# A change to a kernel

A Trainium2 kernel in raw Bass. Each change is traced through the code before it is run; then its result is given, and at the end why.

## The inputs

From the reference program:

~~~python
D_MODEL = 1024
BATCH = 1
SEQ = 256
DEPTH = 2
GRID_W = 64
CTX_LEN = 256
D_FF = ((8 * D_MODEL // 3 + 255) // 256) * 256
HALF_STEP = 0.5
N_MOD = 9
RMS_EPS = 1e-6
NEG_INF = -1e30
CONV_CH = D_MODEL // 4
CONV_K = 3
POOL_CH = D_MODEL // 4
POOL_WINDOWS = (2, 4, 8, 16)
POOL_GROUP = POOL_CH // 4
NA_HEAD_DIM = 64
NA_CH = D_MODEL // 2
NA_HEADS = NA_CH // NA_HEAD_DIM
NA_KH_MAX = 8
NA_KW = 16
NA_QC = 16
NA_KB = NA_QC + NA_KW - 1
D_MIX = CONV_CH + POOL_CH + NA_CH
OFF_B = CONV_CH
OFF_C = 2 * CONV_CH
OFF_P = 3 * CONV_CH
OFF_Q = 3 * CONV_CH + POOL_CH
OFF_K = OFF_Q + NA_CH
OFF_V = OFF_K + NA_CH
D_IN = OFF_V + NA_CH
DEPTH_2 = 1
D_MIX_2 = D_MODEL
RET_HEADS = 4
RET_DK = 128
RET_DV = 128
RET_CHUNK = 128
NSA_HEADS = 8
NSA_KV_GROUPS = 2
NSA_HPG = NSA_HEADS // NSA_KV_GROUPS
NSA_DH = 64
CMP_LEN = 32
CMP_STRIDE = 16
CMP_HID = 256
SEL_BLOCK = 64
SEL_TOPN = 16
WINDOW = 512
Q_BLOCK = 128
FORCED_SCORE = 1e9
ROPE_THETA = 10000.0
PEER_HEADS = 8
PEER_NKEYS = 128
def setup_inputs(seed=0):
    out = dict(first_inputs(seed))
    for name, value in second_inputs(seed + 1).items():
        if name != "x":
            out[name + "_2"] = value
    return out
def setup_inputs(seed=0):
    import zlib
    import numpy as np
    out = dict(_drawn_inputs(seed))
    spreads = {}
    factors = {'b_mod': 3.187,
     'norm_g': 4.059,
     'rpb': 8.0,
     'b_ada_2': 3.094,
     'g_norm_mix_2': 7.786,
     'pe_cmp_k_2': 8.0,
     'pe_cmp_v_2': 7.004,
     'w_cmp_k1_2': 3.443,
     'b_cmp_k1_2': 8.0,
     'w_cmp_k2_2': 3.182,
     'b_cmp_v1_2': 41.377,
     'g_norm_ffn_2': 6.626,
     'g_norm_final_2': 7.736}
    for name, (base, spread) in spreads.items():
        noise = np.random.default_rng([zlib.crc32(name.encode()), seed]).standard_normal(out[name].shape)
        drawn = base * np.exp(spread * noise) if base else spread * noise
        out[name] = __import__('jax').numpy.asarray(drawn.astype(out[name].dtype))
    for name, factor in factors.items():
        out[name] = (out[name] * factor).astype(out[name].dtype)
    return out
~~~

## The kernel

This version passes the check below. Parts that the changes do not touch are left out, as marked.

~~~python
from contextlib import ExitStack
import numpy as np
import concourse.bass as bass
from concourse import mybir
F32 = mybir.dt.float32
F32R = mybir.dt.float32r
U32 = mybir.dt.uint32
ALU = mybir.AluOpType
ACT = mybir.ActivationFunctionType
AX = mybir.AxisListType.X
P = 128
D = 1024
KT = D // P
S = 256
# ... lines 15 to 31 left out
CH_B, CH_C, CH_POOL, CH_Q, CH_K = 2, 4, 6, 8, 12
NA_H, DH = 8, 64
GRID = 64
BIAS_ROWS = 6
R_Q, R_K, N_Q, N_KC, N_KS, N_KW, N_VC, R_G = 0, 4, 8, 12, 13, 14, 15, 16
# ... lines 37 to 39 left out
NSA_H, NSA_G = 8, 2
CMP_LEN, CMP_STRIDE = 32, 16
NCB = (S - CMP_LEN) // CMP_STRIDE + 1
PH, TOPK, NK = 8, 16, 128
# ... lines 44 to 46 left out
    at = 0
# ... lines 48 to 57 left out
    at = 0
# ... lines 59 to 66 left out
        self.sem, self.base = sem, base
    def at(self, n):
        return n + self.base
class Signal:
    def __init__(self, ctx, nc, name):
        self.sem = ctx.enter_context(nc.semaphore(name))
        self.base = 0
    def at(self, n):
        return n + self.base
    def passed(self, n):
        self.base += n
    def take(self, n):
        span = Span(self.sem, self.base)
        self.base += n
        return span
class Stream:
    def __init__(self, ctx, nc, segments):
        self.nc, self.segments = nc, segments
        self.ring = ctx.enter_context(nc.sbuf_tensor("weight_ring", [P, NS, UNIT], F32))
        self.hi = ctx.enter_context(nc.sbuf_tensor("weight_hi", [P, 2, UNIT], F32R))
        self.lo = ctx.enter_context(nc.sbuf_tensor("weight_lo", [P, 2, UNIT], F32R))
# ... lines 88 to 91 left out
        self.total = sum(n for _, n in segments)
        self.g0 = 0
    def take(self, n):
        view = Units(self, self.g0)
        self.g0 += n
        return view
# ... lines 98 to 121 left out
    def chunk(self, pe, c, j, out, x, n=KT, ready=None, before=0):
        for i in range(2):
            w_hi, w_lo = self.half(pe, c, j, i)
            for kt in range(KT // 2 * i, min(KT // 2 * (i + 1), n)):
# ... lines 126 to 128 left out
                last = product(self.nc, out, [((w_hi[:, b], w_lo[:, b]), x(kt))], start=(kt == 0), stop=(kt == n - 1))
            last.then_inc(self.used, 1)
    def load(self, eng, lo, hi):
        hi = min(hi, self.total)
# ... lines 133 to 150 left out
class Units(Stream):
    def __init__(self, stream, g0):
        self.nc, self.segments, self.total, self.g0 = stream.nc, stream.segments, stream.total, g0
        self.ring, self.hi, self.lo = stream.ring, stream.hi, stream.lo
        self.loaded, self.rounded, self.split, self.used = stream.loaded, stream.rounded, stream.split, stream.used
    def pair(self, pe, outs, x, ready):
        nc = self.nc
        for kt in range(KT):
# ... lines 159 to 163 left out
            for j in range(2):
                last = product(nc, outs[j], [((w[j][0][:, b], w[j][1][:, b]), x(kt))], start=(kt == 0), stop=(kt == KT - 1))
# ... lines 166 to 168 left out
def product(nc, out, pairs, start=True, stop=True):
# ... lines 170 to 182 left out
class Chip:
    def __init__(self, ctx, nc, dram):
        def sb(name, shape, dt=F32):
            return ctx.enter_context(nc.sbuf_tensor(name, shape, dt))
# ... lines 187 to 189 left out
        self.bank = [ctx.enter_context(nc.psum_tensor(f"bank{b}", [P, 512], F32)) for b in range(8)]
# ... lines 191 to 208 left out
        self.evicted, self.biased, self.x2_there = sig("evicted"), sig("biased"), sig("x2_there")
# ... lines 210 to 212 left out
        self.product, self.copied, self.added = sig("product"), sig("copied"), sig("added")
# ... lines 214 to 230 left out
        self.scored, self.scores_read, self.maxed = sig("scored"), sig("scores_read"), sig("maxed")
        self.exped, self.probs, self.turned = sig("exped"), sig("probs"), sig("turned")
        self.moved, self.mixed = sig("moved"), sig("mixed")
    def keep_warm(self, pe, bank, n):
        for _ in range(n):
            self.nc.tensor.matmul(self.bank[bank][:, 0:P], self.ones[:, :], self.ident[:, :], start=True, stop=True)
    def col(self, name, at=0, n=None):
        lo, size = COLS[name]
        return self.cols[:, lo + at:lo + (size if n is None else at + n)]
    def take(self, ctx, width, words):
        sb = lambda name, shape, dt: ctx.enter_context(self.nc.sbuf_tensor(f"{name}_{width}", shape, dt))
        self.hi, self.lo = sb("operand_hi", [P, KT, width], F32R), sb("operand_lo", [P, KT, width], F32R)
        self.arena, self.words = sb("arena", [P, words], F32), words
    def take_more(self, ctx, name, words=0, **more):
        sb = lambda n, shape, dt: ctx.enter_context(self.nc.sbuf_tensor(f"{n}_{name}", shape, dt))
# ... lines 246 to 249 left out
    def part(self, at, *shape):
        n = int(np.prod(shape))
        if at < self.words:
            assert at + n <= self.words
            flat = self.arena[:, at:at + n]
        else:
            flat = self.extension[:, at - self.words:at - self.words + n]
        if len(shape) == 1:
            return flat
        if len(shape) == 2:
            return flat.rearrange("p (a b) -> p a b", b=shape[1])
        return flat.rearrange("p (a b c) -> p a b c", b=shape[1], c=shape[2])
A_X, A_H, A_RSTD = 0, 4096, 8192
A_Y = A_H
A_WORDS = A_RSTD + 1024
A_U = A_WORDS
A_V = A_U + 8192
# ... lines 267 to 273 stand in the diff
A_GATE = A_ACC + 2 * 1024
A_FFN = A_GATE + 2 * T2 - A_WORDS
def in_order(eng, signal, instruction):
    signal.passed(1)
    instruction.then_inc(signal.sem, 1)
    eng.wait_ge(signal.sem, signal.base)
class OldNorm:
    def __init__(self, chip, x, h, root, rstd, gain, shift, groups, width, split=True):
        self.chip, self.x, self.h, self.root, self.rstd = chip, x, h, root, rstd
        self.gain, self.shift, self.groups, self.t = gain, shift, groups, width
        self.split = split
    def scalar(self, act):
# ... lines 286 to 289 left out
        for kt in range(KT):
# ... lines 291 to 296 left out
        for kt in range(KT):
# ... lines 298 to 305 left out
        for kt in range(KT):
# ... lines 307 to 314 left out
        for kt in range(KT):
# ... lines 316 to 325 left out
        for kt in range(KT):
# ... lines 327 to 329 left out
        for kt in range(KT):
# ... lines 331 to 346 left out
class Norm:
    def __init__(self, chip, x, h, gain, shift, groups, after=None, first=0, spare=3, adds=KT - 2):
        self.chip, self.x, self.h, self.gain, self.shift = chip, x, h, gain, shift
        self.groups, self.width, self.after, self.first, self.spare = groups, groups[-1][1], after, first, spare
        self.hi, self.lo = chip.hi, chip.lo
# ... lines 352 to 354 left out
        self.squared, self.summed = chip.squared.take(KT), chip.summed.take(1)
        self.gathered = chip.gathered.take(0 if self.by_sums else adds)
        self.rooted, self.inverted, self.rstd_there = chip.rooted.take(1), chip.inverted.take(1), chip.rstd_there.take(1)
        n = KT * len(groups)
        self.scaled, self.h_ready, self.split_in = chip.scaled.take(n), chip.h_ready.take(n), chip.split_in.take(KT)
        self.blocks = self.width // P
    def warm(self, act):
        at = self.warm_at
# ... lines 363 to 376 left out
        for kt in (range(KT) if self.by_sums else (0, KT - 1)):
# ... lines 378 to 411 left out
        lo, hi = self.groups[g]
# ... lines 413 to 418 left out
        for kt in range(KT):
# ... lines 420 to 425 left out
        lo, hi = self.groups[g]
# ... lines 427 to 433 left out
        for kt in range(KT):
# ... lines 435 to 439 left out
class DoubleNorm(Norm):
    def __init__(self, chip, x, h, after, first, final_gain):
# ... lines 442 to 444 left out
        self.ratio = chip.ratio.take(1)
        self.x2_there = chip.x2_there.take(KT)
# ... lines 447 to 489 left out
class Start:
    def __init__(self, chip, stream, norm):
        self.chip, self.norm = chip, norm
# ... lines 493 to 497 left out
        self.table, self.loaded_x, self.silued = chip.table.take(16), chip.loaded_x.take(16), chip.silued.take(1)
        self.first_summed, self.copied, self.turned = chip.first_summed.take(self.n), chip.copied.take(self.n), chip.turned.take(self.n)
    def sync(self, sp):
        chip, d = self.chip, self.chip.dram
# ... lines 502 to 506 left out
        chip, nc, d = self.chip, self.chip.nc, self.chip.dram
# ... lines 508 to 520 left out
    def tensor(self, pe):
        chip, nc = self.chip, self.chip.nc
        def turn(l):
            pe.wait_ge(self.copied.sem, self.copied.at(l + 1))
# ... lines 525 to 531 left out
        for l in range(self.n):
            pe.wait_ge(chip.mod_first[l % self.slots].sem, 16 * (l // self.slots + 1))
            if l >= 2:
                pe.wait_ge(self.copied.sem, self.copied.at(l - 1))
# ... lines 536 to 544 left out
    def scalar(self, act):
        chip, nc = self.chip, self.chip.nc
# ... lines 547 to 552 left out
        for kt in range(KT):
            self.norm.square(act, kt)
        self.norm.root(act)
        for l in range(self.n):
# ... lines 557 to 559 left out
            nc.scalar.activation(self.sums[0:2, l % 2, :], chip.bank[l % 2][0:2, 0:256], ACT.Copy)\
                .then_inc(self.copied.sem, 1)
# ... lines 562 to 564 left out
        chip, nc = self.chip, self.chip.nc
# ... lines 566 to 576 left out
class Modulation:
    def __init__(self, chip, first, n, groups, early=0):
        self.chip, self.first, self.n, self.groups, self.early = chip, first, n // 2, groups, early
# ... lines 580 to 583 left out
        self.hi, self.lo = chip.extra["mod_hi"], chip.extra["mod_lo"]
        self.loaded = [s.take(32 * (self.n // 2)) for s in chip.mod_loaded]
        self.stepped = chip.mod_step.take(self.steps * self.n)
        self.rounded, self.halved, self.summed = (s.take(self.n) for s in (chip.mod_rounded, chip.mod_split, chip.mod_summed))
# ... lines 588 to 594 left out
    def gpsimd(self, pool):
        c, nc = self.chip, self.chip.nc
        def take(i, j):
            d = 2 * i + j
            pool.wait_ge(self.rounded.sem, self.rounded.at(d + 1))
            if d:
                pool.wait_ge(self.summed.sem, self.summed.at(d))
            n = 512 * self.groups
            nc.gpsimd.tensor_tensor(self.lo[:, 0:n], self.flat(j), self.hi[:, 0:n].bitcast(F32), ALU.subtract)\
                .then_inc(self.halved.sem, 1)
        for i in range(self.n // 2 - 1):
            for j in range(2):
                pool.wait_ge(self.stepped.sem, self.stepped.at(self.steps * (2 * i + j + 1)))
                self.load(pool, i + 1, j)
                take(i, j)
        for j in range(2):
            take(self.n // 2 - 1, j)
# ... lines 612 to 621 left out
        for kt in (2 * quarter, 2 * quarter + 1):
# ... lines 623 to 688 left out
def norm1(chip, layer, i, width, after=None, first=0, spare=3):
# ... lines 690 to 695 left out
    part = ([P, max(HIDDEN), T2], F32R)
    mod = ([P, 1024], F32R)
    chip.take_more(ctx, name, A_FFN, hidden_hi=part, hidden_lo=part, mod_hi=mod, mod_lo=mod)
class Ffn:
    def __init__(self, chip, stream, layer, which, norm, work=None, finish=None, gate_first=False, mixed_in=None):
        self.chip, self.layer, self.which, self.norm, self.t = chip, layer, which, norm, norm.width
        self.work, self.finish, self.gate_first, self.mixed_in = work, finish, gate_first, mixed_in
        self.x = chip.part(A_X, KT, T2)
        self.hi, self.lo = chip.hi, chip.lo
        self.hid_hi, self.hid_lo = chip.extra["hidden_hi"], chip.extra["hidden_lo"]
        self.gate_buf = chip.part(A_GATE, 2, T2)
        self.units = stream.take(FFN_UNITS)
        self.ffn_step, self.silu_done, self.gated = chip.ffn_step.take(2 * FT), chip.silu_done.take(FT), chip.gated.take(FT)
        self.added = chip.added.take(3 * KT)
# ... lines 710 to 724 left out
        chip, units, work, t = self.chip, self.units, self.work, self.t
# ... lines 726 to 757 left out
        chip, nc, units, work, t = self.chip, self.chip.nc, self.units, self.work, self.t
# ... lines 759 to 787 left out
        chip, nc, units, work, t = self.chip, self.chip.nc, self.units, self.work, self.t
# ... lines 789 to 830 left out
class MixIn:
    def __init__(self, chip, stream, layer, last, norm, ffn):
        self.chip, self.layer, self.last, self.norm, self.ffn = chip, layer, last, norm, ffn
        self.hi, self.lo = chip.hi, chip.lo
        self.u, self.v = chip.part(A_U, 16, T2), chip.part(A_V, 4, 512)
        self.bias = chip.part(A_BIAS, NA_H * BIAS_ROWS * GRID)
        self.width = [S if last and n < CH_K else T2 for n in range(16)]
        self.units = stream.take(20)
        self.table, self.evicted, self.biased = chip.table.take(48), chip.evicted.take(20), chip.biased.take(1)
    def sync(self, sp):
        chip, d = self.chip, self.chip.dram
# ... lines 842 to 848 left out
    def gpsimd(self, pool):
        chip, nc = self.chip, self.chip.nc
        pool.wait_ge(self.table.sem, self.table.at(48))
        pool.wait_ge(self.evicted.sem, self.evicted.at(4))
        for half in range(2):
            b = self.bias[half * GRID:(half + 1) * GRID, :].rearrange("p (r k) -> p r k", k=GRID)
            lo, hi = b[:, :, 0:GRID - 16], b[:, :, 16:GRID]
            in_order(pool, chip.pool_step, nc.gpsimd.affine_select(
                out=lo, in_=lo, compare_op=ALU.is_ge, fill=NEG, base=8,
                pattern=[[0, NA_H * BIAS_ROWS], [1, GRID - 16]], channel_multiplier=-1))
            last = nc.gpsimd.affine_select(
                out=hi, in_=hi, compare_op=ALU.is_ge, fill=NEG, base=7 - 16,
                pattern=[[0, NA_H * BIAS_ROWS], [-1, GRID - 16]], channel_multiplier=1)
# ... lines 862 to 865 left out
    def tensor(self, pe):
        chip, nc, units, hi, lo = self.chip, self.chip.nc, self.units, self.hi, self.lo
# ... lines 868 to 878 left out
        for n in range(4):
            for i in range(2):
                w = units.half(pe, 0, 16 + n, i)
                for tt in range(4):
                    q, kt = slice(tt * P, (tt + 1) * P), 2 * n + i
                    mm = product(nc, chip.bank[4 + tt][:, :], [((hi[:, kt, q], lo[:, kt, q]), w)],
                                 start=(kt == 0), stop=(kt == KT - 1))
                mm.then_inc(units.used, 1)
    def scalar(self, act):
        chip, nc, units = self.chip, self.chip.nc, self.units
# ... lines 889 to 896 left out
        for n in range(4):
            units.round(act, 0, 18 + n)
        act.wait_ge(units.used, units.used_at(19))
        for tt in range(4):
            nc.scalar.activation(self.v[:, tt, :], chip.bank[4 + tt][:, :], ACT.Copy).then_inc(self.evicted.sem, 1)
    def vector(self, dve):
        self.norm.invert(dve)
        self.norm.operands(dve)
        for n in range(20):
            self.units.subtract(dve, 0, n + 2)
class Mix:
    def __init__(self, chip, layer, last, mix_in):
# ... lines 909 to 929 stand in the diff
        chip, nc, layer, u, y, ng, t = self.chip, self.chip.nc, self.layer, self.u, self.y, self.ng, self.t
        eng = nc.gpsimd
        step = lambda ins: in_order(pool, chip.pool_step, ins)
        z, acc, tmp = self.z, self.acc, self.tmp
        evicted = self.mix_in.evicted
        step(eng.memset(z, 0.0))
        pool.wait_ge(evicted.sem, evicted.at(CH_POOL + 2))
        for b in range(2):
            uu = lambda n: u[:, n + b, 0:t].rearrange("p (g s) -> p g s", s=S)
            w = lambda k: chip.col("conv_w", (layer * 3 + k) * 2 + b, 1)
            step(eng.tensor_tensor(z[:, :, 1:S + 1], uu(CH_C), uu(0), ALU.mult))
            step(eng.tensor_scalar(acc, z[:, :, 0:S], w(0), None, ALU.mult))
# ... lines 942 to 946 left out
        for b in range(2):
# ... lines 948 to 952 left out
            for n in range(2 + 2 * b):
                gap, at = 1 << n, (2 << n) - 1
                step(eng.tensor_tensor(dst[:, :, at:wide], src[:, :, at:wide], src[:, :, at - gap:wide - gap], ALU.add))
                src, dst = dst, src
                if n >= 2 * b:
                    half, lo = n - 2 * b, 8 + gap - 1
                    q = slice(64 * half, 64 * half + 64)
                    inv = chip.extra["pool_inv"][q, b, :].unsqueeze(1).to_broadcast([64, ng, S])
                    step(eng.tensor_tensor(out[q, :, :], src[q, :, lo:lo + S], inv, ALU.mult))
            step(eng.tensor_tensor(out, out, vv, ALU.subtract))
        eng.sem_inc(self.mixed.sem, 1)
    def tensor(self, pe):
# ... lines 965 to 979 stand in the diff
            if w >= 2:
                pe.wait_ge(self.copied.sem, self.copied.at(w - 1))
            for kt in range((keys(g)[1] - keys(g)[0]) // P):
                mm = nc.tensor.transpose(chip.bank[2 + w % 2][:, kt * P:(kt + 1) * P],
# ... lines 984 to 1011 stand in the diff
                                  start=True, stop=True)
        mm.then_inc(self.product.sem, 1)
    def scalar(self, act):
        chip, nc, items, keys = self.chip, self.chip.nc, self.items, self.keys
        y, sc, pt, t = self.y, self.sc, self.pt, self.t
        def exps(w):
            g, h, qt = items[w]
            n = keys(g)[1] - keys(g)[0]
            act.wait_ge(self.maxed.sem, self.maxed.at(w + 1))
            nc.scalar.activation(sc[:, w % 4, 0:n], sc[:, w % 4, 0:n], ACT.Exp, bias=chip.nmax[:, w % 4:w % 4 + 1],
                                 accum_out=chip.rsum[:, w % 4:w % 4 + 1]).then_inc(self.exped.sem, 1)
# ... lines 1023 to 1040 stand in the diff
        for w in range(len(items)):
# ... lines 1042 to 1051 stand in the diff
    def vector(self, dve):
        chip, nc, items, keys = self.chip, self.chip.nc, self.items, self.keys
        sc, bias = self.sc, self.bias
# ... lines 1055 to 1061 stand in the diff
            if g == 0:
                r0 = (2 - 2 * qt) * GRID
                nc.vector.scalar_tensor_tensor(s[:, 0:S], bank[:, 0:S], 0.125, bias[:, h, r0:r0 + S], ALU.mult, ALU.add)
                nc.vector.tensor_scalar(s[:, S:T2], bank[:, S:T2], 0.125, None, ALU.mult)\
                    .then_inc(self.scores_read.sem, 1)
            else:
                nc.vector.tensor_scalar(s[:, 0:n], bank[:, 0:n], 0.125, None, ALU.mult)\
                    .then_inc(self.scores_read.sem, 1)
            dve.wait_ge(self.scores_read.sem, self.scores_read.at(w + 1))
            nc.vector.tensor_reduce(chip.nmax[:, w % 4:w % 4 + 1], s[:, 0:n], AX.X, ALU.max, negate=True)\
                .then_inc(self.maxed.sem, 1)
        def normalise(w):
            g, h, qt = items[w]
            n = keys(g)[1] - keys(g)[0]
# ... lines 1076 to 1078 left out
            nc.vector.tensor_scalar(sc[:, w % 4, 0:n], sc[:, w % 4, 0:n], r, None, ALU.mult).then_inc(self.probs.sem, 1)
# ... lines 1080 to 1086 left out
class AddProduct:
    def __init__(self, chip, stream, x, y, gate, groups, mix=None):
        self.chip, self.x, self.y, self.gate, self.groups, self.mix = chip, x, y, gate, groups, mix
        self.hi, self.lo, self.t = chip.hi, chip.lo, groups[-1][1]
        self.units = stream.take(KT)
        self.copied, self.split_in, self.added = chip.copied.take(KT), chip.split_in.take(KT), chip.added.take(KT)
# ... lines 1093 to 1098 left out
        chip, units, t = self.chip, self.units, self.t
# ... lines 1100 to 1105 left out
    def scalar(self, act):
# ... lines 1107 to 1109 left out
        for kt in range(KT):
            nc.scalar.activation(self.hi[:, kt, 0:t], self.y[:, kt, 0:t], ACT.Copy).then_inc(self.copied.sem, 1)
# ... lines 1112 to 1117 left out
    def vector(self, dve):
        chip, nc, units, t = self.chip, self.chip.nc, self.units, self.t
        for kt in range(KT):
            dve.wait_ge(self.copied.sem, self.copied.at(kt + 1))
# ... lines 1122 to 1144 left out
B_SC, B_PTS, B_PTC = B_HID + 128, B_HID + 128 + 2048, B_HID + 128 + 2048 + 1536
# ... lines 1146 to 1155 left out
class Proj:
    def __init__(self, chip, stream, norm):
        self.chip, self.norm = chip, norm
        norm.hi, norm.lo = self.hi, self.lo = chip.hi, chip.lo
# ... lines 1160 to 1164 left out
        self.units = stream.take(28)
        self.table, self.evicted = chip.table.take(80), chip.evicted.take(N_PROJ // 2)
# ... lines 1167 to 1177 left out
    def tensor(self, pe):
        chip, nc, units, hi, lo = self.chip, self.chip.nc, self.units, self.hi, self.lo
# ... lines 1180 to 1188 left out
        for i, width in enumerate((512, 2 * P + 24)):
            for n in range(4):
                for m in range(2):
                    w_hi, w_lo = units.half(pe, 0, N_PROJ + 4 * i + n, m)
                    for tt in range(2):
                        q, kt = slice(tt * P, (tt + 1) * P), 2 * n + m
                        mm = product(nc, chip.bank[2 + 2 * i + tt][:, 0:width],
                                     [((hi[:, kt, q], lo[:, kt, q]), (w_hi[:, 0:width], w_lo[:, 0:width]))],
                                     start=(kt == 0), stop=(kt == KT - 1))
                    mm.then_inc(units.used, 1)
    def scalar(self, act):
        chip, nc, units, u = self.chip, self.chip.nc, self.units, self.u
# ... lines 1201 to 1229 left out
    at, n = TAB[name]
    return chip.part(B_TAB + at, *(shape or (n,)))
def stage_rope(chip):
    nc, u = chip.nc, chip.part(B_U, N_PROJ, S)
    pairs = [(n, min(n + 2, ROPE_ALL)) for n in range(0, ROPE_ALL, 2)]
    with nc.Block() as block:
        @block.tensor
        def _(pe):
            for k, (lo, hi) in enumerate(pairs):
                perm = table(chip, "perm128" if lo < ROPE_WIDE else "perm64")
                mm = nc.tensor.matmul(chip.bank[k][:, 0:(hi - lo) * S], perm,
                                      u[:, lo:hi, :].rearrange("p a b -> p (a b)"), start=True, stop=True)
                mm.then_inc(chip.turned.sem, 1)
        @block.vector
        def _(dve):
# ... lines 1245 to 1255 left out
def stage_retention(chip):
# ... lines 1257 to 1262 left out
    with nc.Block() as block:
        @block.tensor
        def _(pe):
            def scores(h):
                if h >= 2:
                    pe.wait_ge(chip.probs.sem, chip.probs.at(h - 1))
                q, k, b = u[:, R_Q + h, :], u[:, R_K + h, :], chip.bank[h % 2]
                nc.tensor.matmul(b[:, 0:S], k[:, 0:P], q, start=True, stop=True)
                nc.tensor.matmul(b[:, S:384], k[:, P:S], q[:, P:S], start=True, stop=True).then_inc(chip.scored.sem, 1)
            scores(0)
            for h in range(RET_H):
                if h + 1 < RET_H:
                    scores(h + 1)
# ... lines 1276 to 1278 left out
                nc.tensor.matmul(o[:, P:S], rv[:, 1, h * P:(h + 1) * P], sr[:, h % 2, S:384], start=False, stop=True)\
                    .then_inc(chip.product.sem, 1)
            pe.wait_ge(chip.copied.sem, chip.copied.at(2))
# ... lines 1282 to 1289 left out
        def _(act):
            nc.scalar.activation(u[:, R_G:R_G + RET_H, :], u[:, R_G:R_G + RET_H, :], ACT.Silu).then_inc(chip.silu_done.sem, 1)
            for n, part in enumerate(halves):
                act.wait_ge(chip.product.sem, chip.product.at(2 * n + 2))
                nc.scalar.activation(ry[:, part], chip.bank[2 + n][:, :], ACT.Copy).then_inc(chip.copied.sem, 1)
# ... lines 1295 to 1301 left out
        def _(dve):
            for h in range(RET_H):
                dve.wait_ge(chip.scored.sem, chip.scored.at(h + 1))
                if h >= 2:
                    dve.wait_ge(chip.product.sem, chip.product.at(h - 1))
# ... lines 1307 to 1309 left out
            dve.wait_ge(chip.copied.sem, chip.copied.at(2))
# ... lines 1311 to 1320 left out
    for sig, n in ((chip.scored, 4), (chip.probs, 4), (chip.product, 4), (chip.copied, 2), (chip.summed, 4),
                   (chip.squared, 1), (chip.rooted, 1), (chip.scaled, 1), (chip.silu_done, 1)):
        sig.passed(n)
def stage_compress(chip):
# ... lines 1325 to 1335 left out
    sc = s_c[:, :, 0:NCB]
    with nc.Block() as block:
        @block.vector
        def _(dve):
# ... lines 1340 to 1355 left out
            dve.wait_ge(chip.scored.sem, chip.scored.at(1))
            for qt in range(2):
                for g in range(2):
                    last = nc.vector.scalar_tensor_tensor(
                        s_c[:, 8 * qt + g:8 * qt + 8:2, 0:NCB],
                        chip.bank[6 + g][:, 64 * qt:64 * qt + 64].rearrange("p (h n) -> p h n", n=16)[:, :, 0:NCB], 0.125,
                        add[:, qt, 0:NCB].unsqueeze(1).to_broadcast([P, 4, NCB]), ALU.mult, ALU.add)
            in_order(dve, chip.dve_step, last)
            in_order(dve, chip.dve_step, nc.vector.tensor_reduce(top, sc, AX.X, ALU.max))
            nc.vector.tensor_tensor(sc, sc, top.unsqueeze(2).to_broadcast([P, 16, NCB]), ALU.subtract).then_inc(chip.maxed.sem, 1)
            dve.wait_ge(chip.exped.sem, chip.exped.at(1))
            for qt in range(2):
                last = nc.vector.tensor_tensor(s_c[:, 8 * qt:8 * qt + 8, 0:NCB], s_c[:, 8 * qt:8 * qt + 8, 0:NCB],
                                               mask01[:, qt, 0:NCB].unsqueeze(1).to_broadcast([P, 8, NCB]), ALU.mult)
            in_order(dve, chip.dve_step, last)
            in_order(dve, chip.dve_step, nc.vector.tensor_reduce(tot, sc, AX.X, ALU.add))
# ... lines 1372 to 1375 left out
            nc.vector.tensor_tensor(sc, sc, tot.unsqueeze(2).to_broadcast([P, 16, NCB]), ALU.mult).then_inc(chip.probs.sem, 1)
        @block.tensor
        def _(pe):
            pe.wait_ge(chip.gated.sem, chip.gated.at(1))
            for n in range(2):
                for m in range(2):
                    for j in range(16):
                        mm = nc.tensor.matmul(chip.bank[2 * n + m][:, 0:2 * NCB], w1[n][:, j, m * P:(m + 1) * P],
                                              blk[n][:, j, :], start=(j == 0), stop=(j == 15))
                    mm.then_inc(chip.product.sem, 1)
            pe.wait_ge(chip.silu_done.sem, chip.silu_done.at(4))
            for g in range(2):
# ... lines 1388 to 1390 left out
                for m in range(2):
                    mm = nc.tensor.matmul(chip.bank[5][0:NCB, 64 * g:64 * g + 64], hid[1][:, m, g * NCB:(g + 1) * NCB],
                                          w2[1][:, m, :], start=(m == 0), stop=(m == 1))
            mm.then_inc(chip.product.sem, 1)
            pe.wait_ge(chip.copied.sem, chip.copied.at(1))
            for qt in range(2):
                for hh in range(NSA_H):
                    po, n = 64 * (hh % 2), 4 * qt + hh // 2
                    mm = nc.tensor.matmul(chip.bank[6 + hh % 2][:, n * 16:n * 16 + NCB], u[po:po + 64, N_Q + hh // 2, qt * P:(qt + 1) * P],
                                          kc[po:po + 64, 0:NCB], start=True, stop=True)
            mm.then_inc(chip.scored.sem, 1)
            pe.wait_ge(chip.probs.sem, chip.probs.at(1))
            for hh in range(NSA_H):
                for qt in range(2):
                    n = 2 * hh + qt
                    mm = nc.tensor.matmul(chip.bank[n // 4][0:NCB, (n % 4) * P:(n % 4 + 1) * P], s_c[:, 8 * qt + hh, 0:NCB],
                                          chip.ident[:, :], start=True, stop=True)
            mm.then_inc(chip.turned.sem, 1)
        @block.scalar
        def _(act):
            for n in range(2):
                for m in range(2):
                    act.wait_ge(chip.product.sem, chip.product.at(2 * n + m + 1))
                    nc.scalar.activation(hid[n][:, m, :], chip.bank[2 * n + m][:, 0:2 * NCB], ACT.Gelu_apprx_tanh,
                                         bias=chip.col(("b_cmp_k", "b_cmp_v")[n], m, 1)).then_inc(chip.silu_done.sem, 1)
            act.wait_ge(chip.product.sem, chip.product.at(5))
            nc.scalar.activation(kc[:, 0:NCB], chip.bank[4][:, 0:NCB], ACT.Copy)
            nc.scalar.activation(vc[0:NCB, :, :].rearrange("p a b -> p (a b)"), chip.bank[5][0:NCB, 0:P], ACT.Copy).then_inc(chip.copied.sem, 1)
            act.wait_ge(chip.maxed.sem, chip.maxed.at(1))
            nc.scalar.activation(sc, sc, ACT.Exp).then_inc(chip.exped.sem, 1)
# ... lines 1421 to 1423 left out
    for sig, n in ((chip.gated, 1), (chip.scored, 1), (chip.maxed, 1), (chip.exped, 1), (chip.probs, 1), (chip.product, 5),
                   (chip.silu_done, 4), (chip.copied, 1), (chip.turned, 1)):
        sig.passed(n)
def stage_sparse(chip):
    nc = chip.nc
    u, vs, y = chip.part(B_U, N_PROJ, S), chip.part(B_VS, 2, S), chip.part(B_Y, KT, S)
    sc, pts, ptc = chip.part(B_SC, 4, 2, S), chip.part(B_PTS, 2, 2, 384), chip.part(B_PTC, NSA_H, S)
    vc, causal = chip.part(B_C + 304, 2, 64), table(chip, "causal")
    items = [(hh, qt) for hh in range(NSA_H) for qt in range(2)]
    with nc.Block() as block:
        @block.tensor
        def _(pe):
            def scores(w):
                hh, qt = items[w]
                po, nk = 64 * (hh % 2), P * (qt + 1)
                if w >= 2:
                    pe.wait_ge(chip.scores_read.sem, chip.scores_read.at(w - 1))
                for br, chunk in enumerate((N_KS, N_KW)):
                    mm = nc.tensor.matmul(chip.bank[w % 2][:, br * S:br * S + nk], u[po:po + 64, N_Q + hh // 2, qt * P:(qt + 1) * P],
                                          u[po:po + 64, chunk, 0:nk], start=True, stop=True)
                mm.then_inc(chip.scored.sem, 1)
            def transposes(w):
                hh, qt = items[w]
                pe.wait_ge(chip.probs.sem, chip.probs.at(w + 1))
                if w >= 2:
                    pe.wait_ge(chip.copied.sem, chip.copied.at(w - 1))
                for br in range(2):
                    for kt in range(qt + 1):
                        mm = nc.tensor.transpose(chip.bank[2 + w % 2][:, (2 * br + kt) * P:(2 * br + kt + 1) * P],
                                                 sc[:, w % 4, br, kt * P:(kt + 1) * P], chip.ident[:, :])
                mm.then_inc(chip.turned.sem, 1)
            def values(hh):
                g = hh % 2
                pe.wait_ge(chip.copied.sem, chip.copied.at(2 * hh + 2))
                if hh >= 2:
                    pe.wait_ge(chip.moved.sem, chip.moved.at(hh - 1))
                o = chip.bank[4 + hh % 2][64 * g:64 * g + 64, :]
                for br in range(2):
                    v = slice(br * P + g * 64, br * P + g * 64 + 64)
                    nc.tensor.matmul(o[:, 0:S], vs[:, 0, v], pts[:, hh % 2, br, 0:S], start=(br == 0), stop=False)
                    nc.tensor.matmul(o[:, P:S], vs[:, 1, v], pts[:, hh % 2, br, S:384], start=False, stop=False)
                nc.tensor.matmul(o[:, 0:S], vc[0:NCB, g, :], ptc[0:NCB, hh, :], start=False, stop=True).then_inc(chip.product.sem, 1)
            for w in range(3):
                scores(w)
            for w in range(len(items)):
                if w + 3 < len(items):
                    scores(w + 3)
                transposes(w)
                if w >= 2 and w % 2 == 0:
                    values(w // 2 - 1)
            values(NSA_H - 1)
        @block.scalar
        def _(act):
            def exps(w):
                hh, qt = items[w]
                nk = P * (qt + 1)
                act.wait_ge(chip.maxed.sem, chip.maxed.at(w + 1))
                for br in range(2):
                    last = nc.scalar.activation(sc[:, w % 4, br, 0:nk], sc[:, w % 4, br, 0:nk], ACT.Exp,
                                                bias=chip.nmax4[:, w % 4, br:br + 1], accum_out=chip.rsum4[:, w % 4, br:br + 1])
                last.then_inc(chip.exped.sem, 1)
            def copies(w):
                hh, qt = items[w]
                act.wait_ge(chip.turned.sem, chip.turned.at(w + 1))
                if hh >= 2:
                    act.wait_ge(chip.product.sem, chip.product.at(hh - 1))
                src = chip.bank[2 + w % 2][:, :].rearrange("p (b k) -> p b k", b=2)
                nc.scalar.activation(pts[:, hh % 2, :, P * qt:P * qt + P * (qt + 1)], src[:, :, 0:P * (qt + 1)], ACT.Copy)\
                    .then_inc(chip.copied.sem, 1)
            def move(hh):
                po = 64 * (hh % 2)
                act.wait_ge(chip.product.sem, chip.product.at(hh + 1))
                nc.scalar.activation(y[po:po + 64, 4 + hh // 2, :], chip.bank[4 + hh % 2][po:po + 64, 0:S], ACT.Copy)\
                    .then_inc(chip.moved.sem, 1)
            exps(0)
            exps(1)
            for w in range(len(items)):
# ... lines 1501 to 1503 left out
                if w >= 3 and w % 2 == 1:
                    move(w // 2 - 1)
            move(NSA_H - 1)
        @block.vector
        def _(dve):
            def scale(w):
                hh, qt = items[w]
                nk = P * (qt + 1)
                s = sc[:, w % 4, :, 0:nk]
                dve.wait_ge(chip.scored.sem, chip.scored.at(w + 1))
                if w >= 4:
                    dve.wait_ge(chip.turned.sem, chip.turned.at(w - 3))
                nc.vector.scalar_tensor_tensor(s, chip.bank[w % 2][:, :].rearrange("p (b k) -> p b k", b=2)[:, :, 0:nk], 0.125,
                                               causal[:, S - nk:S].unsqueeze(1).to_broadcast([P, 2, nk]), ALU.mult, ALU.add)\
                    .then_inc(chip.scores_read.sem, 1)
                dve.wait_ge(chip.scores_read.sem, chip.scores_read.at(w + 1))
                nc.vector.tensor_reduce(chip.nmax4[:, w % 4, :], s, AX.X, ALU.max, negate=True).then_inc(chip.maxed.sem, 1)
            def normalise(w):
                hh, qt = items[w]
                nk = P * (qt + 1)
                s, r = sc[:, w % 4, :, 0:nk], chip.rsum4[:, w % 4, :]
                dve.wait_ge(chip.exped.sem, chip.exped.at(w + 1))
                in_order(dve, chip.dve_step, nc.vector.reciprocal(r, r))
                in_order(dve, chip.dve_step, nc.vector.tensor_tensor(r, r, chip.gates[:, qt, 3 * hh + 1:3 * hh + 3], ALU.mult))
# ... lines 1528 to 1535 left out
    for sig in (chip.scored, chip.scores_read, chip.maxed, chip.exped, chip.probs, chip.turned, chip.copied):
        sig.passed(n)
    chip.product.passed(NSA_H)
    chip.moved.passed(NSA_H)
class Scores:
    def __init__(self, chip, stream, norm):
        self.chip, self.norm = chip, norm
        self.hi, self.lo = chip.hi, chip.lo
        self.keys = chip.part(E_KEYS, 16 * NK)
        self.q, self.s = chip.part(E_Q, 16, S), chip.part(E_SC, 2, 16, NK)
        self.units = stream.take(16)
        self.table, self.evicted, self.scored = chip.table.take(16), chip.evicted.take(8), chip.scored.take(1)
    def sync(self, sp):
        sp.dma_start(self.keys, self.chip.dram["subkeys"]).then_inc(self.table.sem, 16)
# ... lines 1550 to 1552 left out
    def tensor(self, pe):
        chip, nc, units, q, keys = self.chip, self.chip.nc, self.units, self.q, self.keys
# ... lines 1555 to 1565 left out
        for tt in range(2):
            for n in range(16):
                mm = nc.tensor.matmul(chip.bank[4 * tt + n // 4][:, (n % 4) * NK:(n % 4 + 1) * NK],
                                      q[:, n, tt * P:(tt + 1) * P], keys[:, n * NK:(n + 1) * NK], start=True, stop=True)
        mm.then_inc(self.scored.sem, 1)
    def scalar(self, act):
        chip, nc, units, q = self.chip, self.chip.nc, self.units, self.q
# ... lines 1573 to 1585 left out
        act.wait_ge(self.scored.sem, self.scored.at(1))
# ... lines 1587 to 1602 left out
def stage_retrieve(chip):
# ... lines 1604 to 1621 left out
    with nc.Block() as block:
        @block.gpsimd
        def _(pool):
# ... lines 1625 to 1634 left out
        def _(dve):
# ... lines 1636 to 1646 left out
            def best(values, index, source, spare, lo=0, hi=0):
                both = list(zip(values, index, source, spare))
# ... lines 1649 to 1711 left out
        def _(act):
# ... lines 1713 to 1726 left out
        def _(pe):
# ... lines 1728 to 1737 left out
            for tt in range(2):
                pe.wait_ge(chip.probs.sem, chip.probs.at(tt + 1))
                for n in range(3):
                    mm = nc.tensor.transpose(chip.bank[tt][:, n * P:(n + 1) * P], slots[:, n, :], chip.ident[:, :])
                mm.then_inc(chip.turned.sem, 1)
# ... lines 1743 to 1750 left out
def stage_experts(chip, stream):
# ... lines 1752 to 1755 left out
    with nc.Block() as block:
        @block.sync
        def _(sp):
            stream.load_ahead(sp, 2 * steps)
        @block.tensor
        def _(pe):
            def down(c, j, at):
                stream.chunk(pe, c, j, chip.bank[at][:, 0:S], lambda kt: (chip.hi[:, kt, :], chip.lo[:, kt, :]))
            def up(c, j, k, at, first=False, last=False):
                pe.wait_ge(chip.gated.sem, chip.gated.at(k + 1))
                for half in range(2):
                    w = stream.half(pe, c, j, half)
                    for tt in range(2):
                        q = slice(tt * P, (tt + 1) * P)
                        mm = product(nc, chip.bank[4 + 2 * tt + half][:, :], [((g_hi[:, at, q], g_lo[:, at, q]), w)],
                                     start=first, stop=last)
                    mm.then_inc(stream.used, 1)
# ... lines 1773 to 1787 left out
        def _(act):
# ... lines 1789 to 1800 left out
        def _(dve):
# ... lines 1802 to 1823 left out
def stage_finish(chip, out):
# ... lines 1825 to 1828 left out
    with nc.Block() as block:
        @block.scalar
        def _(act):
            for n in range(4):
                nc.scalar.activation(o[:, n // 2, (n % 2) * 512:(n % 2 + 1) * 512], chip.bank[4 + n][:, :], ACT.Copy)\
                    .then_inc(chip.copied.sem, 1)
        @block.tensor
        def _(pe):
            pe.wait_ge(chip.copied.sem, chip.copied.at(4))
            for kt in range(KT):
                for tt in range(2):
                    mm = nc.tensor.transpose(chip.bank[kt // 2][:, (kt % 2) * S + tt * P:(kt % 2) * S + (tt + 1) * P],
                                             o[:, tt, kt * P:(kt + 1) * P], chip.ident[:, :])
                mm.then_inc(chip.turned.sem, 1)
        @block.vector
        def _(dve):
# ... lines 1845 to 1848 left out
    chip.copied.passed(4)
    chip.turned.passed(KT)
    with nc.Block() as block:
# ... lines 1852 to 1855 left out
        def _(sp):
# ... lines 1857 to 1859 left out
def run(nc, stages):
    with nc.Block() as block:
        @block.sync
        def _(sp):
# ... lines 1864 to 1866 left out
        def _(pool):
# ... lines 1868 to 1870 left out
        def _(pe):
# ... lines 1872 to 1874 left out
        def _(act):
# ... lines 1876 to 1878 left out
        def _(dve):
            for stage in stages:
                stage.vector(dve)
def build(nc, dram, out):
    with ExitStack() as ctx:
        chip = Chip(ctx, nc, dram)
# ... lines 1885 to 1890 left out
        with ExitStack() as first:
            chip.take(first, T2, A_WORDS)
# ... lines 1893 to 1926 left out
        with ExitStack() as second:
            chip.take(second, S, B_WORDS)
# ... lines 1929 to 1943 left out
def _layout(inp):
# ... lines 1945 to 1983 left out
    rpb = np.zeros((LAYERS, NA_H, 7, 2 * GRID - 1), inp["rpb"].dtype)
    rpb[..., GRID - 16:GRID + 15] = inp["rpb"][:, :, 4:11, :]
    t = np.stack([rpb[..., GRID - 1 - q:2 * GRID - 1 - q] for q in range(GRID)], axis=1)
    a["rel_bias"] = np.concatenate([t[:, :, :, 1:7], t[:, :, :, 0:6]], axis=1).reshape(LAYERS, P, NA_H * BIAS_ROWS * GRID)
# ... lines 1988 to 2038 left out
    ok = np.stack([(CMP_STRIDE * n[None, :] + CMP_LEN - 1 <= q[:, None] + P * qt) & (n[None, :] < NCB) for qt in range(2)], axis=1)
# ... lines 2040 to 2055 left out
~~~

## The check

Each version is built for the chip and then run in the instruction-level simulator with its race detector on. The run must end, and the outputs must be finite and agree with the reference within bounds. A version can fail by a data race, a semaphore race, a deadlock, NaN or inf, wrong values, a read of memory that it has not written, or a refusal by the build. The simulator fills memory that was never written with NaN and refuses most reads of bytes that still belong to an earlier tile.

## Change 1, to the kernel above

~~~diff
--- before.py
+++ after.py
@@ -267,7 +267,7 @@
 A_BIAS = A_V + 2048
 A_SC = A_BIAS + NA_H * BIAS_ROWS * GRID
 A_PT = A_SC + 2048
-A_POOL = A_PT + 2048
+A_POOL = A_PT + 4096
 A_MIXER = A_POOL + 2048 - A_WORDS
 A_MOD = A_WORDS
 A_ACC = A_MOD + 4 * MOD_UNIT
@@ -909,21 +909,25 @@
         self.chip, self.layer, self.mix_in = chip, layer, mix_in
         self.u, self.v, self.y = chip.part(A_U, 16, T2), chip.part(A_V, 4, 512), chip.part(A_Y, KT, T2)
         self.bias = chip.part(A_BIAS, NA_H, BIAS_ROWS * GRID)
-        self.sc, self.pt = chip.part(A_SC, 4, 512), chip.part(A_PT, 2, 4, S)
+        self.sc, self.pt = chip.part(A_SC, 4, 512), chip.part(A_PT, 8, 4 * P)
         self.ng = ng = 1 if last else 2
         self.t = ng * S
         self.z = chip.part(A_POOL, ng, S + 2)
         self.acc, self.tmp = chip.part(A_POOL + 544, ng, S), chip.part(A_POOL + 1088, ng, S)
         self.wide = S + 16
         self.a, self.c = chip.part(A_POOL, ng, self.wide), chip.part(A_POOL + 544, ng, self.wide)
-        self.items = [(g, h, qt) for g in range(ng) for h in range(NA_H) for qt in range(2)]
+        self.items = [(g, 2 * hp + j, qt) for g in range(ng) for hp in range(NA_H // 2) for qt in range(2) for j in range(2)]
         n = len(self.items)
         self.scored, self.scores_read, self.maxed, self.exped, self.probs, self.turned, self.copied = (
             s.take(n) for s in (chip.scored, chip.scores_read, chip.maxed, chip.exped, chip.probs, chip.turned, chip.copied))
-        self.product, self.moved, self.mixed = chip.product.take(n // 2 + 1), chip.moved.take(n // 2), chip.mixed.take(1)
+        self.product, self.moved, self.mixed = chip.product.take(n // 4 + 1), chip.moved.take(n // 4), chip.mixed.take(1)
         self.y_there = chip.y_there.take(2)
     def keys(self, g):
         return (0, T2) if g == 0 else (S, T2)
+    def score_bank(self, w):
+        return (0, 1, 6, 7)[w % 4]
+    def turned_probs(self, n, j, kt):
+        return self.pt[:, 4 * (n % 2) + kt, :].rearrange("p (j q) -> p j q", j=2)[:, j, :]
     def sync(self, sp):
         pass
     def gpsimd(self, pool):
@@ -965,15 +969,16 @@
         chip, nc, items, keys = self.chip, self.chip.nc, self.items, self.keys
         u, v, y, sc, pt, t = self.u, self.v, self.y, self.sc, self.pt, self.t
         evicted = self.mix_in.evicted
-        def scores(w):
-            g, h, qt = items[w]
-            lo, hi = keys(g)
-            po, q0 = 64 * (h % 2), g * S + qt * P
-            if w >= 2:
-                pe.wait_ge(self.scores_read.sem, self.scores_read.at(w - 1))
-            nc.tensor.matmul(chip.bank[w % 2][:, 0:hi - lo], u[po:po + 64, CH_Q + h // 2, q0:q0 + P],
-                             u[po:po + 64, CH_K + h // 2, lo:hi], start=True, stop=True)\
-                .then_inc(self.scored.sem, 1)
+        def scores(n):
+            if n >= 2:
+                pe.wait_ge(self.scores_read.sem, self.scores_read.at(2 * n - 2))
+            for w in (2 * n, 2 * n + 1):
+                g, h, qt = items[w]
+                lo, hi = keys(g)
+                po, q0 = 64 * (h % 2), g * S + qt * P
+                nc.tensor.matmul(chip.bank[self.score_bank(w)][:, 0:hi - lo], u[po:po + 64, CH_Q + h // 2, q0:q0 + P],
+                                 u[po:po + 64, CH_K + h // 2, lo:hi], start=True, stop=True)\
+                    .then_inc(self.scored.sem, 1)
         def transposes(w):
             g, h, qt = items[w]
             pe.wait_ge(self.probs.sem, self.probs.at(w + 1))
@@ -984,28 +989,29 @@
                                          sc[:, w % 4, kt * P:(kt + 1) * P], chip.ident[:, :])
             mm.then_inc(self.turned.sem, 1)
         def values(n):
-            g, h, _ = items[2 * n]
-            po = 64 * (h % 2)
-            pe.wait_ge(self.copied.sem, self.copied.at(2 * n + 2))
+            pe.wait_ge(self.copied.sem, self.copied.at(4 * n + 4))
             if n >= 2:
                 pe.wait_ge(self.moved.sem, self.moved.at(n - 1))
+            g, _, _ = items[4 * n]
             nkt = (keys(g)[1] - keys(g)[0]) // P
             for kt in range(nkt):
-                mm = nc.tensor.matmul(chip.bank[4 + n % 2][po:po + 64, 0:S],
-                                      v[:, kt + 4 - nkt, h * DH:(h + 1) * DH], pt[:, n % 2, kt, :],
-                                      start=(kt == 0), stop=(kt == nkt - 1))
+                for j in range(2):
+                    h = items[4 * n + j][1]
+                    mm = nc.tensor.matmul(chip.bank[4 + n % 2][64 * j:64 * j + 64, 0:S],
+                                          v[:, kt + 4 - nkt, h * DH:(h + 1) * DH], self.turned_probs(n, j, kt),
+                                          start=(kt == 0), stop=(kt == nkt - 1))
             mm.then_inc(self.product.sem, 1)
         pe.wait_ge(evicted.sem, evicted.at(16))
-        for w in range(3):
-            scores(w)
+        scores(0)
+        scores(1)
         pe.wait_ge(evicted.sem, evicted.at(20))
         for w in range(len(items)):
-            if w + 3 < len(items):
-                scores(w + 3)
             transposes(w)
-            if w >= 2 and w % 2 == 0:
-                values(w // 2 - 1)
-        values(len(items) // 2 - 1)
+            if w % 2 and w // 2 + 2 < len(items) // 2:
+                scores(w // 2 + 2)
+            if w >= 5 and w % 4 == 1:
+                values(w // 4 - 1)
+        values(len(items) // 4 - 1)
         pe.wait_ge(self.mixed.sem, self.mixed.at(1))
         for b in range(2):
             mm = nc.tensor.matmul(chip.bank[6 + b][:, 0:t], chip.extra["pool_w"][:, b, :], y[:, 2 + b, 0:t],
@@ -1023,18 +1029,18 @@
         def copies(w):
             g, h, qt = items[w]
             nkt = (keys(g)[1] - keys(g)[0]) // P
-            n = w // 2
+            n = w // 4
             act.wait_ge(self.turned.sem, self.turned.at(w + 1))
             if n >= 2:
                 act.wait_ge(self.product.sem, self.product.at(n - 1))
-            nc.scalar.activation(pt[:, n % 2, 0:nkt, qt * P:(qt + 1) * P],
+            at = S * (w % 2) + P * qt
+            nc.scalar.activation(pt[:, 4 * (n % 2):4 * (n % 2) + nkt, at:at + P],
                                  chip.bank[2 + w % 2][:, 0:nkt * P].rearrange("p (k q) -> p k q", q=P), ACT.Copy)\
                 .then_inc(self.copied.sem, 1)
         def move(n):
-            g, h, _ = items[2 * n]
-            po = 64 * (h % 2)
+            g, h, _ = items[4 * n]
             act.wait_ge(self.product.sem, self.product.at(n + 1))
-            nc.scalar.activation(y[po:po + 64, 4 + h // 2, g * S:(g + 1) * S], chip.bank[4 + n % 2][po:po + 64, 0:S],
+            nc.scalar.activation(y[:, 4 + h // 2, g * S:(g + 1) * S], chip.bank[4 + n % 2][:, 0:S],
                                  ACT.Copy).then_inc(self.moved.sem, 1)
         exps(0)
         exps(1)
@@ -1042,10 +1048,10 @@
             if w + 2 < len(items):
                 exps(w + 2)
             copies(w)
-            if w >= 3 and w % 2 == 1:
-                move(w // 2 - 1)
-        move(len(items) // 2 - 1)
-        act.wait_ge(self.product.sem, self.product.at(len(items) // 2 + 1))
+            if w >= 6 and w % 4 == 2:
+                move(w // 4 - 1)
+        move(len(items) // 4 - 1)
+        act.wait_ge(self.product.sem, self.product.at(len(items) // 4 + 1))
         for b in range(2):
             nc.scalar.activation(y[:, 2 + b, 0:t], chip.bank[6 + b][:, 0:t], ACT.Copy,
                                  scale=chip.col("pool_scale", self.layer * 2 + b, 1)).then_inc(self.y_there.sem, 1)
@@ -1055,7 +1061,7 @@
         def scale(w):
             g, h, qt = items[w]
             n = keys(g)[1] - keys(g)[0]
-            s, bank = sc[:, w % 4, :], chip.bank[w % 2]
+            s, bank = sc[:, w % 4, :], chip.bank[self.score_bank(w)]
             dve.wait_ge(self.scored.sem, self.scored.at(w + 1))
             if w >= 4:
                 dve.wait_ge(self.turned.sem, self.turned.at(w - 3))
~~~

### Trace

1. Hunks in order.
   - Constants: `A_POOL` moves up by 2048 words, and `A_MIXER` with it.
   - `Mix.__init__`: `pt` becomes `[8, 512]`, and items are ordered (g, head pair, qt, j). `product` takes n//4+1 and `moved` n//4. New `score_bank` gives (0, 1, 6, 7), and `turned_probs` is added.
   - `tensor`, scores: a pair is issued per call, into banks 0/1 or 6/7.
   - `tensor`, values and main loop: two heads per values call, into banks 4/5. The prologue is two score calls, and lookahead moves after the transposes.
   - `scalar`: `copies` and `move` are re-indexed by w//4, and `move` covers 128 partitions.
   - `vector`: `scale` reads `score_bank(w)`.

2. Layout. `A_U`=9216, `A_V`=17408, `A_BIAS`=19456, `A_SC`=22528, `A_PT`=24576. The new `pt` has 8*512 = 4096 words and ends at 28672, which is the new `A_POOL`. `A_MIXER` = 28672+2048-9216 = 21504 words, 8 KiB per partition more. The ring size, `NS`, `UNIT` and the remaining buffers are left out, so no SBUF total can be formed.

3. Index map. w = 4n+2*qt+j, with n = 4g+hp. `copies` writes rows 4*(n%2)+kt at column 256*j+128*qt. For w=6 (n=1, qt=1, j=0) that is rows 4.., columns 128:256. `turned_probs(1, 0, kt)` reads row 4+kt, columns 0:256, filled by w=4 and w=6. Every column read has been written once copied reaches 4n+4, which is what `values` waits for. Closed.

4. Reuse of `pt`. `copies(8)` has n=2 and waits for product 1, posted by `values(0)`, the last user of rows 0 to 3. `values(0)` is issued at PE w=5, before `transposes(8)`, so the wait can be met. At the end n=7: `copies(28)` waits for product 6, and `values(5)` is issued at w=25. Closed.

5. Values matmuls. For n=0, j=0 writes bank 4 partitions 0:64 and j=1 writes 64:128. Do the two open groups clear each other? The Trainium skill's PSUM page bounds `first_mm` clearing to the written quadrants: 0-1 for one and 2-3 for the other. Both contract over 128 partitions, so they are column tiles, not different row tiles. `move(0)` waits for product 1, attached to the last matmul, and TensorE matmuls complete in program order. `values(2)` waits for moved 1, posted at ACT w=6. Closed.

6. Move and counts. Head h=2*hp sits on partitions 0:64 and h+1 on 64:128 of chunk 4+hp, so `y[:, 4 + h // 2, ...]` holds both. With ng=2 there are 32 items, 8 values and 8 moves; the pool matmuls make product 9, matching `len(items) // 4 + 1`. With ng=1: 4 values, and 5. Closed.

7. Score-bank reuse in the steady state. `scores(2)` writes banks 0/1 for w=4,5 and waits for scores_read 2, covering w=0,1. `scores(3)` writes 6/7 after scores_read 4, covering w=2,3. `scores(15)` waits for 28, covering w=26,27. In each call, row tiles 0 and 64 write two different banks, which satisfies the row-tile rule. Closed.

8. First trips, which have no scores_read wait. `scores(0)` takes w=0,1 in banks 0,1, and `scores(1)` takes w=2,3 in banks 6,7. What did banks 6 and 7 hold? `MixIn.tensor` ends with `product(nc, chip.bank[4 + tt][:, :], ...)` for tt 0..3: the V product for token blocks 2 and 3 sits there. Its reader is ACT: `nc.scalar.activation(self.v[:, tt, :], chip.bank[4 + tt][:, :], ACT.Copy).then_inc(self.evicted.sem, 1)`. These four are the last of 20 increments, so bank 6 is free at evicted 19 and bank 7 at evicted 20.

9. Does any PE wait cover that before `scores(1)`? The printed order is `pe.wait_ge(evicted.sem, evicted.at(16))`, `scores(0)`, `scores(1)`, then `pe.wait_ge(evicted.sem, evicted.at(20))`. Count 16 covers only the u chunks. `if n >= 2:` skips the wait for n=1. PE program order places the V matmuls before the score matmuls but says nothing of the ACT reads. ACT starts those reads only after `act.wait_ge(units.used, units.used_at(19))`, the PE's completion of the V groups. At that moment PE is free to run `scores(0)` and `scores(1)`, while ACT reads banks 4 and 5 first. Before the change the three initial scores stayed in banks 0/1, and everything touching higher banks followed the wait for 20.

10. Consequence. The matmul for w=2 writes `bank[6][:, 0:512]` with `start=True`, and w=3 writes bank 7; both are unordered with the ACT reads of the same bytes. The skill's PSUM page calls TensorE-write with ScalarE-read in one bank and quadrant a collision that the hardware does not arbitrate. If the write lands first, v receives scores. A race detector needs only the missing order.

11. Final pool matmuls in banks 6/7. With ng=2 the last pair, n=15, also used 6/7. `values(7)` waits for copied 32, which follows turned, probs and scores_read for w=31. Ordered, closed.

12. Lookahead on DVE. `scores(2)` now follows `transposes(1)`, which needs probs 2. If `scale(4)` came before `normalise(1)`, there would be a cycle. The DVE loop is left out, so this is not decided. ACT's `exps(w + 2)` reaches w=4 only after `copies(1)`, which is compatible. Any such stall would in any case come after the prologue of step 9.

13. Forecast. The early use of banks 6/7 by `scores(1)` is unordered on every schedule and is met in the first Mix stage, before any possible stall. Wrong values in v would be its result, but the detector should report the unordered access first. Space stays unformed and the DVE lookahead undecided; both rank below it. A data race on a PSUM bank is expected.

Verdict before the run: it fails with a data race (chance of passing: 4 in 100).

### Result

The version failed with a data race.

~~~text
PsumBankConflict: PSUM bank conflict (core 0): Activation READ(bank6) and the earlier PE WRITE(bank6) both use PSUM bank 6, partitions 0-31, and nothing orders them: the earlier instruction is PE instruction #2470 and engine Activation is only synchronized with PE instructions through #2467.
Prior Instruction I-3796 :  PE Matmult out=[dt.float32@bank6_set:[[512, 128], [1, 512]]] in=[dt.float32@extension_mixer0_set+6144:[[21504, 64], [1, 512]], dt.float32@extension_mixer0_set+4224:[[21504, 64], [1, 128]]] start_tensor_calc=True stop_tensor_calc=True tile_size=(64, 128) tile_position=(0, 0)  update:S[scored]++1
Current Instruction I-12478 : ACT Activation out=[dt.float32@extension_mixer0_set+9216:[[21504, 128], [1, 512]]] in=[dt.float32@bank6_set:[[512, 128], [1, 512]], 0, 1, 0] func=ActivationFunctionType.Copy  update:S[evicted]++1
~~~

## Trying a fix

Steps 8 to 10 found this. In the message, the PE write to bank6 with `tile_position=(0, 0)` is the score matmul for w=2 from `scores(1)`, and the Activation read of bank6 updating `evicted` is the V copy for tt=2. PE is instruction #2470, while Activation is synchronized only through #2467. The score matmul must follow `evicted.at(20)`, which also frees bank 7.

~~~diff
--- before.py
+++ after.py
@@ -1004,6 +1004,6 @@
         pe.wait_ge(evicted.sem, evicted.at(16))
         scores(0)
+        pe.wait_ge(evicted.sem, evicted.at(20))
         scores(1)
-        pe.wait_ge(evicted.sem, evicted.at(20))
         for w in range(len(items)):
             transposes(w)
~~~

Evicted 20 follows the ACT copies out of banks 6 and 7, so `scores(1)` can no longer overtake them; `scores(0)` touches only banks 0 and 1 and may stay early. The copies need only the V products, already issued, so the wait can be met. No count or space changes. The larger risk is the left-out DVE loop: a `scale(4)` placed before `normalise(1)` would deadlock against the later `scores(2)`. A lookahead of two, like ACT's, is likely and safe. Chance of passing: 82 in 100.

The patched version passed the check.

The pass confirms that waiting for `evicted.at(20)` before `scores(1)` cures the fault; the patched version was not run on a chip. The score matmul of w=2 by itself needs only `evicted.at(19)`, since it writes bank 6 alone; the count of 20 is what w=3 needs for bank 7, and one wait serves the pair. The only safe overlap that this gives up is w=2 beside the V copy out of bank 7. The forecast's DVE lookahead of two was a guess at left-out lines: the pass excludes a deadlock, but does not show that distance.

## Why change 1 failed

A quadrant of a PSUM bank may be written again only after its last reader of the earlier contents, here ACT's V copy, and program order on the PE does not supply that. Before the change the three initial scores used banks 0 and 1 alone, and the first access of `Mix.tensor` to a higher bank stood behind `evicted.at(20)`.

A chip could be harmed: by the Trainium skill's PSUM page a TensorE write at the same time as a ScalarE read in one bank and quadrant raises an error and spoils data, and a write landing earlier would leave scores in `v`. The rule comes from that page and the message; no chip run was made.

The trace in hindsight. The trace's forecast was right. Steps 8 and 9 decided it, and step 10 named the bank and the item that the message reports.

Step 12 rested on left-out DVE lines, and step 2 formed no space total. The patched version keeps the new order of items, the later score lookahead and the larger `pt`, and it passed, so neither doubt stops the build or the simulator run. The same pass agrees with the closures of steps 3 to 7 and 11.

To carry over. When a change spreads a prologue over more PSUM banks, look up the last reader of each added bank before the prologue, and check that a wait, directly or through a chain of waits, orders that read before the first write, especially where a reuse wait is skipped for the first trips.
